# A change to a kernel

A Trainium2 kernel in raw Bass for eight cores. Each change is traced through the code before it is run; then its result is given, and at the end why.

## The inputs

From the reference program:

~~~python
D_MODEL = 1024
BATCH = 16
SEQ = 2048
DEPTH = 2
EPS = 1e-6
POOL_WINDOWS = (2, 4, 8, 16)
POOL_GROUPS = 4
POOL_DH = D_MODEL // 8
POOL_WIDTH = POOL_GROUPS * POOL_DH
CONV_WIDTH = D_MODEL // 2
CONV_K = 3
AB_IN = POOL_WIDTH + 3 * CONV_WIDTH
AB_OUT = POOL_WIDTH + CONV_WIDTH
SGU_CHUNK = 128
SGU_GROUPS = 4
SGU_DH = D_MODEL // 8
SGU_WIDTH = SGU_GROUPS * SGU_DH
SB_HEADS = 8
SB_DH = 64
SB_WIDTH = SB_HEADS * SB_DH
SB_BLOCK = 128
CD_IN = 2 * SGU_WIDTH + 3 * SB_WIDTH
CD_OUT = SGU_WIDTH + SB_WIDTH
D_FF = 4 * D_MODEL
N_AB = (DEPTH + 1) // 2
N_CD = DEPTH // 2
kernel_name = 'hybrid_pool_conv_sgu_stickbreak_trunk'
def setup_inputs(seed: int = 0) -> dict:
    key = jax.random.key(seed)
    ks = jax.random.split(key, 20)
    nrm = jax.random.normal
    f32 = jnp.float32
    res_scale = 1.0 / math.sqrt(2 * DEPTH)
    return {
        'x': nrm(ks[0], (BATCH, SEQ, D_MODEL), f32),
        'mix_norm_g': 1.0 + 0.01 * nrm(ks[1], (DEPTH, D_MODEL), f32),
        'mlp_norm_g': 1.0 + 0.01 * nrm(ks[2], (DEPTH, D_MODEL), f32),
        'ab_w_in': nrm(ks[3], (N_AB, D_MODEL, AB_IN), f32) * D_MODEL ** -0.5,
        'pool_w': nrm(ks[4], (N_AB, POOL_GROUPS, POOL_DH, POOL_DH), f32) * POOL_DH ** -0.5,
        'pool_scale': 1.0 + 0.02 * nrm(ks[5], (N_AB, POOL_GROUPS, POOL_DH), f32),
        'conv_w': nrm(ks[6], (N_AB, CONV_K, CONV_WIDTH), f32) * CONV_K ** -0.5,
        'conv_b': 0.01 * nrm(ks[7], (N_AB, CONV_WIDTH), f32),
        'ab_w_out': nrm(ks[8], (N_AB, AB_OUT, D_MODEL), f32) * AB_OUT ** -0.5 * res_scale,
        'cd_w_in': nrm(ks[9], (N_CD, D_MODEL, CD_IN), f32) * D_MODEL ** -0.5,
        'sgu_norm_g': 1.0 + 0.01 * nrm(ks[10], (N_CD, SGU_WIDTH), f32),
        'sgu_norm_b': 0.01 * nrm(ks[11], (N_CD, SGU_WIDTH), f32),
        'sgu_w': nrm(ks[12], (N_CD, SGU_GROUPS, SGU_CHUNK, SGU_CHUNK), f32) * SGU_CHUNK ** -0.5,
        'sgu_b': 1.0 + 0.01 * nrm(ks[13], (N_CD, SGU_GROUPS, SGU_CHUNK), f32),
        'cd_w_out': nrm(ks[14], (N_CD, CD_OUT, D_MODEL), f32) * CD_OUT ** -0.5 * res_scale,
        'mlp_w1': nrm(ks[15], (DEPTH, D_MODEL, D_FF), f32) * D_MODEL ** -0.5,
        'mlp_w2': nrm(ks[16], (DEPTH, D_FF, D_MODEL), f32) * D_FF ** -0.5 * res_scale,
        'final_norm_g': 1.0 + 0.01 * nrm(ks[17], (D_MODEL,), f32),
    }
~~~

## The kernel

This version passes the check below. Parts that the changes do not touch are left out, as marked.

~~~python
import contextlib
import numpy as np
import concourse.bass as bass
import concourse.mybir as mybir
from concourse.bass_utils import run_bass_kernel_spmd
F32 = mybir.dt.float32
BF16 = mybir.dt.bfloat16
AF = mybir.ActivationFunctionType
ALU = mybir.AluOpType
NCORES = 8
SEQ = 2048
D = 1024
NSEQ = 2
EPS = 1e-6
NEG = -30000.0
ENGS = ("pe", "act", "dve", "pool", "sp")
# ... lines 17 to 51 left out
    def __init__(self):
        self.w = None
        self.rs = []
class Op:
    __slots__ = ("eng", "fn", "deps", "dma", "dur", "lat", "nbytes", "idx", "late", "start", "end",
                 "sig", "chan", "val", "val2", "vc", "waits", "succ", "npend", "ready", "aset", "boost")
SEMLAT = 0.12
# ... lines 59 to 66 stand in the diff
    def alias(self, new, old):
        pend = []
        for t in old:
            if t.w is not None:
                pend.append(t.w)
            pend.extend(t.rs)
        pend = list(dict.fromkeys(pend))
        for t in new:
            t.rs = t.rs + pend
    def op(self, eng, fn, rd=(), wr=(), dur=0.1, dma=None, nbytes=0, lat=0.0, aset=None, boost=0.0):
        o = Op()
        o.boost = boost
        o.eng = eng
        o.fn = fn
        o.dma = dma
        o.dur = dur
        o.lat = lat
        o.nbytes = nbytes
        o.aset = aset
        o.idx = len(self.ops)
        o.sig = dma is not None
        deps = {}
        for t in rd:
            if t.w is not None:
                deps[t.w] = 1
        for t in wr:
            if t.w is not None:
                deps[t.w] = 1
            for r in t.rs:
                deps[r] = 1
        o.deps = list(deps)
        for t in rd:
            t.rs.append(o)
        for t in wr:
            t.w = o
            t.rs = []
        self.ops.append(o)
        return o
    def order(self):
# ... lines 106 to 120 left out
        for o in reversed(ops):
            extra = o.dur if o.eng == "pe" else o.dur * STRETCH + SLACK
            if o.dma is not None:
                extra += DMA_FIX + 2.0 * o.nbytes / 1e6 / DMA_RATE
            extra += o.lat
# ... lines 126 to 141 left out
        while len(out) < n:
            best = None
            for e in ENGS:
# ... lines 145 to 148 left out
                else:
                    continue
                if best is None or s < best[0]:
# ... lines 152 to 160 left out
            if o.aset is not None and o.aset != aset:
                if aset is not None:
# ... lines 163 to 165 left out
            end = s + d
            if o.dma is not None:
                dma_free = max(dma_free, s + d + 0.5) + o.nbytes / 1e6 / DMA_RATE
                end = dma_free + DMA_FIX
            end += o.lat
            o.end = end
# ... lines 172 to 177 stand in the diff
                    x.ready = r
                x.npend -= 1
                if x.npend == 0:
                    heap_push(ready[x.eng], (x.ready, x.idx))
        self.seq = out
        return out
    def place_waits(self):
# ... lines 185 to 187 left out
        by = {e: [] for e in ENGS}
        for o in self.seq:
            if o.dma is not None:
                g = gen.get(o.dma, 0) + 1
                gen[o.dma] = g
                o.chan = ("dma", o.dma)
# ... lines 194 to 201 left out
            for d in sorted(o.deps, key=lambda d: -d.end):
                if o.eng == "pe" and d.eng == "pe" and d.dma is None:
                    continue
                if c.get(d.chan, -1) >= d.val:
                    continue
# ... lines 207 to 212 left out
            o.waits = list(best.values())
# ... lines 214 to 216 left out
        self.by = by
        self.dma_keys = list(gen)
        for e in ENGS:
            k = 0
            for o in by[e]:
                if o.dma is None and o.sig:
                    k += 1
                    o.val2 = k
    def prepare(self, nc, st, finals):
        esem = {e: st.enter_context(nc.semaphore("s_" + e)) for e in ENGS}
        dsem = {k: st.enter_context(nc.semaphore("d_%d" % i)) for i, k in enumerate(self.dma_keys)}
        def semval(d):
            if d.dma is not None:
                return dsem[d.dma], 16 * d.val
            return esem[d.eng], d.val2
        def run(name, eng):
            for o in self.by[name]:
# ... lines 234 to 237 left out
                if o.dma is not None:
                    ins.then_inc(dsem[o.dma], 16)
                elif o.sig:
                    ins.then_inc(esem[name], 1)
        def wait_for(eng, d):
            s, v = semval(d)
            eng.wait_ge(s, v)
# ... lines 245 to 251 left out
class GOp:
    __slots__ = ("eng", "fn", "waits", "dma", "chan", "val", "sig", "vc", "idx", "val2")
class GSched:
# ... lines 255 to 259 left out
    def alias(self, new_lts, old_lts):
        pend = []
        for t in old_lts:
            if t.w is not None:
                pend.append(t.w)
            pend.extend(t.rs)
        for t in new_lts:
            t.rs = list(t.rs) + pend
    def op(self, eng, fn, reads=(), writes=(), dma_key=None):
        o = GOp()
        o.eng = eng
        o.fn = fn
        o.dma = dma_key is not None
        o.sig = o.dma
        o.idx = len(self.ops[eng])
        deps = []
        for t in reads:
            if t.w is not None:
# ... lines 278 to 283 left out
        waits = []
# ... lines 285 to 298 left out
        o.waits = list(best.values())
# ... lines 300 to 357 left out
def _prep_weights(inp):
# ... lines 359 to 401 left out
    cf = np.concatenate([
        gv, rc.reshape(128, 64),
        np.tile(inp["sgu_norm_g"][0].reshape(1, 512), (128, 1)),
        np.tile(inp["sgu_norm_b"][0].reshape(1, 512), (128, 1)),
        np.tile(inp["sgu_b"][0].reshape(1, 512), (128, 1)),
        np.full((128, 512), -0.5, np.float32),
# ... lines 408 to 419 left out
    sg = np.concatenate([wT, tril], axis=1).astype(np.float32)
    return dict(wblk=wblk, wmov=wmov, cf=cf, cb=cb, sg=sg)
def _prep_new(inp):
    def col(v, n):
        return v.reshape(n, 128).T
    cf = np.zeros((128, 144), np.float32)
# ... lines 426 to 437 left out
    bsb = np.ascontiguousarray(np.broadcast_to(inp["sgu_b"][0].reshape(1, 512), (128, 512))).astype(np.float32)
# ... lines 439 to 445 left out
class GeneralBuilder:
# ... lines 447 to 449 left out
        self.S = GSched(nc)
        self.xT, self.wblk, self.wmov, self.cf_d, self.cb_d, self.sg_d, self.oT = dram
# ... lines 452 to 457 left out
        self.blk_use = 0
        self.bank_rr = 0
    def sb(self, name, shape, dt, off=None):
# ... lines 461 to 463 left out
        nbytes = n * (4 if dt == F32 else 2)
        nbytes = (nbytes + 31) // 32 * 32
# ... lines 466 to 475 left out
        self.xn, _ = self.sb("xn", [128, 8, SEQ], BF16)
        self.mix, _ = self.sb("mix", [128, 8, SEQ], BF16)
        self.wring, _ = self.sb("wring", [128, GRING, 1024], BF16)
        self.cf, _ = self.sb("cfs", [128, 2176], F32)
        self.cb, _ = self.sb("cbs", [128, 1152], BF16)
        self.wmt, _ = self.sb("wmt", [128, 512], BF16)
        self.ms, _ = self.sb("ms", [128, 2, 512], F32)
# ... lines 483 to 519 left out
        self.sgst, o = self.sb("sgst", [128, 1024], F32, off=o)
# ... lines 521 to 577 left out
        self.S.alias([t for t in cur if t not in keep], old)
# ... lines 579 to 623 left out
        S = self.S
# ... lines 625 to 631 left out
    def load_x(self, s):
        for t in range(4):
            for c in range(8):
                ts = slice(t * 512, (t + 1) * 512)
                self.S.op("sp", (lambda c, ts: (lambda e: e.dma_start(
                    out=self.hT[:, c, ts], in_=self.xT[s, c * 128:(c + 1) * 128, ts])))(c, ts),
                          writes=[self.L_h[c][t]], dma_key=("h", c, t))
    def rmsnorm(self, gcol, final_seq=None):
        S = self.S
        hT, ms, cf = self.hT, self.ms, self.cf
# ... lines 642 to 647 left out
        for t in range(4):
# ... lines 649 to 655 left out
            S.op("act", (lambda bi, m: (lambda e: e.activation(out=ms[:, m, :], in_=self.bank_ap(bi), func=AF.Ln,
                                                               scale=1.0 / D, bias=cf[:, 60:61])))(bi, m),
                 reads=[self.L_bank[bi], self.L_cf], writes=[self.L_ms[m]])
            S.op("act", (lambda m: (lambda e: e.activation(out=ms[:, m, :], in_=ms[:, m, :], func=AF.Exp,
                                                           scale=-0.5)))(m),
# ... lines 661 to 687 left out
        S = self.S
# ... lines 689 to 709 left out
    def layer0(self):
        S = self.S
        cf = self.cf
# ... lines 713 to 735 left out
        for i in range(4):
# ... lines 737 to 772 left out
            while d < wdw:
                dst = (PX1, PX2)[k % 2]
# ... lines 775 to 797 left out
    def layer1(self):
        S = self.S
        cf = self.cf
# ... lines 801 to 812 left out
        bsb = cf[:, 1152:1664]
# ... lines 814 to 938 left out
    def att_item(self, a, ln, h, Tq, b, zi, avb):
        S = self.S
# ... lines 941 to 981 left out
        def st2():
            rd = L_q + L_k + [self.L_cb, L_Lp] + ([] if first else [L_Cs])
            S.op("pe", lambda pe: zmm(pe, True), reads=rd, writes=L_z)
# ... lines 985 to 1004 left out
    def build(self, st):
        self.blk_total = self.nseq * NBLK
        self.setup()
        for s in range(self.nseq):
            assert self.blk_use == s * NBLK
            self.load_x(s)
# ... lines 1011 to 1013 left out
        return self.S.prepare(st, final_waits=self.out_ops)
class Builder:
    def __init__(self, wseq=None):
        nc = self.nc = bass.Bass("TRN2", target_bir_lowering=False)
        self.S = Sched()
# ... lines 1019 to 1021 left out
        self.cf_d = nc.dram_tensor("cf", [128, 2176], F32, kind="ExternalInput").ap()
        self.cb_d = nc.dram_tensor("cb", [128, 1152], F32, kind="ExternalInput").ap()
        self.sg_d = nc.dram_tensor("sg", [128, 1024], F32, kind="ExternalInput").ap()
        self.ncf_d = nc.dram_tensor("ncf", [128, 144], F32, kind="ExternalInput").ap()
        self.bsb_d = nc.dram_tensor("bsb", [128, 512], F32, kind="ExternalInput").ap()
        self.ncb_d = nc.dram_tensor("ncb", [128, 1408], F32, kind="ExternalInput").ap()
        self.oT = nc.dram_tensor("oT", [NSEQ, D, SEQ], F32, kind="ExternalOutput").ap()
# ... lines 1029 to 1031 left out
        self.recording = wseq is None
        self.wseq = [] if wseq is None else wseq
        self.blk_next = 0
        self.blk_use = 0
        self.blk_free = 0
        self.rr = {}
        self.finals = []
        self.alloc()
    def sb(self, name, shape, dt, at=None):
# ... lines 1041 to 1043 left out
        nbytes = (n * (2 if dt == BF16 else 4) + 31) // 32 * 32
        if at is None:
            at = self.off
            self.off += nbytes
            assert self.off <= self.lim, (name, self.off)
        return self.nc.alloc_sbuf_tensor_at(name, list(shape), dt, offset=at), at, at + nbytes
    def alloc(self):
        nc = self.nc
        new = self.sb
        self.h = [new("h%d" % s, [128, 2, 8, 512], F32)[0] for s in range(2)]
        xn = [new("xn%d" % s, [128, 2, 8, 512], BF16) for s in range(2)]
        self.xn = [x[0] for x in xn]
        hid = [new("hid%d" % i, [128, 2, 8, 512], BF16) for i in range(2)]
        self.hid = [x[0] for x in hid]
        mx = [new("mix%d" % i, [128, 2, 8, 512], BF16) for i in range(2)]
        self.mx = [x[0] for x in mx]
        self.ring = new("ring", [128, RING, 1024], BF16)[0]
        self.Kh = [new("Kh%d" % s, [128, 4, 256], BF16)[0] for s in range(2)]
        self.Vh = [new("Vh%d" % s, [128, 2, 512], BF16)[0] for s in range(2)]
        self.cf = new("cfs", [128, 144], F32)[0]
        self.R = new("R", [128, 4, 128], F32)[0]
        self.cb = new("cbs", [128, 1408], BF16)[0]
# ... lines 1066 to 1072 stand in the diff
        self.prh = [new("prh%d" % s, [128, 4, 2], F32)[0] for s in range(2)]
        self.pah = [new("pah%d" % s, [128, 4, 16], F32)[0] for s in range(2)]
        self.AT = [new("AT%d" % i, [128, 6, 128], BF16)[0] for i in range(NAT)]
        self.st6 = new("st6", [128, 8, 8], F32)[0]
        at = mx[1][1]
        self.K, _, at = new("K", [128, 4, 1024], BF16, at=at)
        self.V, _, at = new("V", [128, 8, 512], BF16, at=at)
        at = hid[0][1]
        self.XB, _, at = new("XB", [128, 1024], F32, at=at)
        self.PR, _, at = new("PR", [128, 1026], F32, at=at)
        self.Y, _, at = new("Y", [128, 1024], F32, at=at)
        self.PA, _, at = new("PA", [128, 1040], F32, at=at)
        self.X1, _, at = new("X1", [128, 1040], F32, at=at)
        self.X2, _, at = new("X2", [128, 1040], F32, at=at)
# ... lines 1087 to 1093 stand in the diff
        self.stg = [[], []]
        for s in range(2):
            at = xn[s][1]
            for j in range(2):
                self.keep[s][j], _, at = new("keep%d%d" % (s, j), [128, 768], F32, at=at)
                self.C[s][j], _, at = new("C%d%d" % (s, j), [128, 768], F32, at=at)
                self.A[s][j], _, at = new("A%d%d" % (s, j), [128, 768], BF16, at=at)
            assert at <= xn[s][2]
            for j in range(8):
                self.stg[s].append(new("stg%d%d" % (s, j), [128, 512], F32, at=xn[s][1] + j * 2048)[0])
        self.t_h = [[[T() for c in range(8)] for t in range(2)] for s in range(2)]
        self.t_xn = [[[T() for c in range(8)] for t in range(2)] for s in range(2)]
        self.t_hid = [[[T() for c in range(8)] for t in range(2)] for i in range(2)]
        self.t_mx = [[[T() for c in range(8)] for t in range(2)] for i in range(2)]
# ... lines 1108 to 1110 left out
        self.t_cf, self.t_R, self.t_cb, self.t_wmt, self.t_fl, self.t_sg, self.t_ones = T(), T(), T(), T(), T(), T(), T()
        self.t_ms = [T(), T()]
# ... lines 1113 to 1127 left out
    def mx_all(self, i):
        return [x for t in self.t_mx[i] for x in t]
# ... lines 1130 to 1133 left out
    def kv_all(self):
        return [x for a in self.t_K for x in a] + self.t_V
    def att_all(self):
        return self.t_keep + self.t_C + self.t_A
    def bank(self, kind):
        l = BANKS[kind]
        i = self.rr.get(kind, 0)
        self.rr[kind] = i + 1
        return l[i % len(l)]
    def bap(self, i):
        return self.ps[i // 2][:, (i % 2) * 512:(i % 2) * 512 + 512]
    def prefetch(self):
        gate = [self.t_h[0][0][6]] if self.blk_use == 0 else []
        while not self.recording and self.blk_next < len(self.wseq) and self.blk_next < self.blk_free + RING:
            slot = self.blk_next % RING
            kind, b, j = self.wseq[self.blk_next]
            src = self.wblk[b] if kind == 0 else self.wmov[b][:, j * 1024:(j + 1) * 1024]
            self.S.op("pool", (lambda slot, src: (lambda e: e.dma_start(out=self.ring[:, slot, :], in_=src)))(slot, src),
                      rd=gate, wr=[self.t_ring[slot]], dur=0.55, dma=("ring", slot), nbytes=230000)
            self.blk_next += 1
    def take(self, key):
        if self.recording:
            self.wseq.append(key)
        self.prefetch()
        assert self.wseq[self.blk_use] == key
        slot = self.blk_use % RING
        self.blk_use += 1
        return slot
    def release(self):
        self.blk_free = self.blk_use
        self.prefetch()
    def mms(self, out, pairs, rd, wr, dur, skip=False):
# ... lines 1166 to 1172 left out
        return self.S.op("pe", fn, rd=rd, wr=wr, dur=dur)
    def acc(self, out, l, r, start, stop, rd, wr, dur=0.22):
        return self.S.op("pe", lambda e: e.matmul(out, lhsT=l, rhs=r, start=start, stop=stop), rd=rd, wr=wr, dur=dur)
    def act(self, out, in_, func, rd, wr, n, aset=None, **kw):
        return self.S.op("act", lambda e: e.activation(out=out, in_=in_, func=func, **kw), rd=rd, wr=wr,
                         dur=0.17 + n * 0.00083, aset=aset)
    def tt(self, eng, out, a, b, op, rd, wr, dur):
        return self.S.op(eng, lambda e: e.tensor_tensor(out=out, in0=a, in1=b, op=op), rd=rd, wr=wr, dur=dur)
    def stt(self, out, a, sc, b, op0, op1, rd, wr, dur=0.8, eng="dve"):
        return self.S.op(eng, lambda e: e.scalar_tensor_tensor(out=out, in0=a, scalar=sc, in1=b, op0=op0, op1=op1),
                         rd=rd, wr=wr, dur=dur)
    def ts(self, eng, out, a, s1, s2, op0, op1, rd, wr, dur):
        kw = {} if op1 is None else {"op1": op1}
        return self.S.op(eng, lambda e: e.tensor_scalar(out=out, in0=a, scalar1=s1, scalar2=s2, op0=op0, **kw),
                         rd=rd, wr=wr, dur=dur)
    def cp(self, eng, out, a, rd, wr, dur):
        return self.S.op(eng, lambda e: e.tensor_copy(out=out, in_=a), rd=rd, wr=wr, dur=dur)
    def proj(self, key, src, t_src, evac, tiles=(0, 1), fine=False):
        slot = self.take(key)
        tr = self.t_ring[slot]
        for t in tiles:
            bi = self.bank("g")
            if fine:
# ... lines 1196 to 1199 left out
                continue
            pairs = [(self.ring[:, slot, k * 128:(k + 1) * 128], src[:, t, k, :]) for k in range(8)]
            self.mms(self.bap(bi), pairs, [tr] + list(t_src[t]), [self.t_bank[bi]], MM8)
            evac(t, bi)
        self.release()
    def setup(self):
        S = self.S
        S.op("dve", lambda e: e.memset(self.ones[:], 1.0), wr=[self.t_ones], dur=0.1)
        S.op("sp", lambda e: e.dma_start(out=self.cf[:], in_=self.ncf_d), wr=[self.t_cf], dur=0.4, dma="cf", nbytes=73728,
             boost=1000.0)
        self.load_x(0, 0)
# ... lines 1211 to 1225 stand in the diff
        for g in range(4):
            self.stt(self.R[:, g, :], ba[:, g * 128:(g + 1) * 128], self.cf[:, 65 + g:66 + g], self.R[:, g, :],
                     ALU.mult, ALU.add, [self.t_bank[bi], self.t_cf, self.t_R], [self.t_R], 0.35)
    def load_x(self, s, p, tiles=(0, 1)):
        for t in tiles:
            for c in range(8):
                src = self.xT[s, c * 128:(c + 1) * 128, p * 1024 + t * 512:p * 1024 + (t + 1) * 512]
                self.S.op("sp", (lambda t, c, src: (lambda e: e.dma_start(out=self.h[s][:, t, c, :], in_=src)))(t, c, src),
                          wr=[self.t_h[s][t][c]], dur=0.45, dma=("h", s, t, c), nbytes=262144)
    def norm_tile(self, s, t, gcol, final=None, fine=False):
        S = self.S
        h, xn, th, tx = self.h[s], self.xn[s], self.t_h[s][t], self.t_xn[s][t]
        steps = []
        def squares(q):
            def f():
                r = range(q * 4, q * 4 + 4)
                self.act(xn[:, t, q * 4:q * 4 + 4, :], h[:, t, q * 4:q * 4 + 4, :], AF.Square,
                         [th[c] for c in r], [tx[c] for c in r], 2048)
            return f
        st = {}
        def sums():
            self.tt("dve", xn[:, t, 0:4, :], xn[:, t, 0:4, :], xn[:, t, 4:8, :], ALU.add, tx, tx[0:4], 1.22)
            self.tt("dve", xn[:, t, 0:2, :], xn[:, t, 0:2, :], xn[:, t, 2:4, :], ALU.add, tx[0:4], tx[0:2], 0.69)
            self.tt("dve", xn[:, t, 0, :], xn[:, t, 0, :], xn[:, t, 1, :], ALU.add, tx[0:2], tx[0:1], 0.43)
        def rstd():
            bi = self.bank("n")
            if fine:
                for c in range(8):
                    self.acc(self.bap(bi), self.ones[:], xn[:, t, c, :], c == 0, c == 7, [tx[c], self.t_ones], [self.t_bank[bi]])
            else:
                self.mms(self.bap(bi), [(self.ones[:], xn[:, t, 0, :])], [tx[0], self.t_ones], [self.t_bank[bi]], 0.3)
            m = self.rr.get("ms", 0) % 2
            self.rr["ms"] = m + 1
            st["m"] = m
            self.act(self.ms[m][:], self.bap(bi), AF.Ln, [self.t_bank[bi], self.t_cf], [self.t_ms[m]], 512, aset="ln",
                     scale=1.0 / D, bias=self.cf[:, 60:61])
            self.act(self.ms[m][:], self.ms[m][:], AF.Exp, [self.t_ms[m]], [self.t_ms[m]], 512, aset="ln", scale=-0.5)
        def apply(c0, c1):
            def f():
                m = st["m"]
                for c in range(c0, c1):
                    g = self.cf[:, gcol + c:gcol + c + 1]
                    if final is None:
                        self.stt(xn[:, t, c, :], h[:, t, c, :], g, self.ms[m][:], ALU.mult, ALU.mult,
                                 [th[c], self.t_ms[m], self.t_cf], [tx[c]])
# ... lines 1271 to 1276 stand in the diff
                        self.finals.append(S.op("sp", (lambda dst, j: (lambda e: e.dma_start(out=dst, in_=self.stg[s][j][:])))(dst, j),
# ... lines 1278 to 1284 stand in the diff
    def norm(self, s, gcol, final=None):
        return self.norm_tile(s, 0, gcol, final) + self.norm_tile(s, 1, gcol, final)
    def layer0_in(self, s, p, m, tiles=(0, 1), first=True, last=True):
        S = self.S
        mx, tm = self.mx[m], self.t_mx[m]
        xn, tx = self.xn[s], self.t_xn[s]
        cf = self.cf
        XB, PR, Y, PA, X1, X2, pb = self.XB, self.PR, self.Y, self.PA, self.X1, self.X2, self.pb
        t0 = tiles[0]
        W = 512 * len(tiles)
        fw = W / 1024.0
        fresh = p == 0 and t0 == 0
        more = p == 0 or tiles[-1] == 0
        def begin():
# ... lines 1299 to 1305 stand in the diff
                    bi = self.bank("pool")
                    c = (t - t0) * 512
                    self.mms(self.bap(bi), [(self.cb[:, 128 + g * 128:256 + g * 128], pb[:, c:c + 512])],
                             [self.t_cb, self.t_pb], [self.t_bank[bi]], 0.25)
                    self.act(mx[:, t, g, :], self.bap(bi), AF.Copy, [self.t_bank[bi], self.t_cf], [tm[t][g]], 512,
                             scale=cf[:, 40 + g:41 + g])
            return f
        def xb_step(i):
            def f():
                if i == 0:
                    begin()
                def ev(t, bi):
                    c = (t - t0) * 512
                    self.act(XB[:, c:c + 512], self.bap(bi), AF.Copy, [self.t_bank[bi]], [self.t_XB[t - t0]], 512)
                self.proj((0, 4 * i, 0), xn, tx, ev, tiles, fine=fresh and i == 0)
            return f
        def gc_step(i):
            def f():
                if fresh:
                    S.op("pool", lambda e: e.memset(PR[:, 0:2], 0.0), wr=[self.t_PR], dur=0.1)
                else:
                    self.cp("pool", PR[:, 0:2], self.prh[s][:, i, :], [self.t_prh[s][i]], [self.t_PR], 0.3)
                def ev(t, bi):
                    c = (t - t0) * 512
                    self.tt("dve", PR[:, 2 + c:514 + c], self.bap(bi), XB[:, c:c + 512], ALU.mult,
                            [self.t_bank[bi], self.t_XB[t - t0]], [self.t_PR], 0.69)
                self.proj((0, 4 * i + 1, 0), xn, tx, ev, tiles)
                w0, w1, w2 = (cf[:, 44 + k * 4 + i:45 + k * 4 + i] for k in range(3))
                b = cf[:, 56 + i:57 + i]
                self.act(Y[:, 0:W], PR[:, 2:2 + W], AF.Identity, [self.t_PR, self.t_cf], [self.t_Y], W, scale=w2, bias=b)
                self.stt(Y[:, 0:W], PR[:, 1:1 + W], w1, Y[:, 0:W], ALU.mult, ALU.add, [self.t_PR, self.t_Y, self.t_cf],
                         [self.t_Y], 0.15 + 1.15 * fw)
                self.stt(Y[:, 0:W], PR[:, 0:W], w0, Y[:, 0:W], ALU.mult, ALU.add, [self.t_PR, self.t_Y, self.t_cf],
                         [self.t_Y], 0.15 + 1.15 * fw)
                if more:
                    self.cp("pool", self.prh[s][:, i, :], PR[:, W:W + 2], [self.t_PR], [self.t_prh[s][i]], 0.35)
            return f
        def gb_step(i):
            def f():
                def ev(t, bi):
                    c = (t - t0) * 512
                    self.tt("dve", mx[:, t, 4 + i, :], self.bap(bi), Y[:, c:c + 512], ALU.mult,
                            [self.t_bank[bi], self.t_Y], [tm[t][4 + i]], 0.69)
                self.proj((0, 4 * i + 2, 0), xn, tx, ev, tiles)
                if i > 0:
                    pool_mm(4 - i)()
            return f
        def a_step(i):
            def f():
                g = 3 - i
                wdw = 2 ** (g + 1)
                if fresh:
                    S.op("pool", lambda e: e.memset(PA[:, 0:16], 0.0), wr=[self.t_PA[2]], dur=0.1)
                else:
                    self.cp("pool", PA[:, 0:16], self.pah[s][:, g, :], [self.t_pah[s][g]], [self.t_PA[2]], 0.37)
                def ev(t, bi):
                    c = (t - t0) * 512
                    self.act(PA[:, 16 + c:528 + c], self.bap(bi), AF.Copy, [self.t_bank[bi]], [self.t_PA[t - t0]], 512)
                self.proj((0, 4 * i + 3, 0), xn, tx, ev, tiles)
                tPA = self.t_PA[0:len(tiles)] + [self.t_PA[2]]
                src, tsrc = PA, tPA
                d = 1
                k = 0
                while d < wdw:
                    dst, td = ((X1, self.t_X1), (X2, self.t_X2))[k % 2]
                    k += 1
                    lo = 2 * d
                    self.tt("pool", dst[:, lo:16 + W], src[:, lo:16 + W], src[:, lo - d:16 + W - d], ALU.add, list(tsrc),
                            [td], 0.15 + 1.9 * fw)
                    src, tsrc = dst, [td]
                    d *= 2
                tmp, tt_ = ((X2, self.t_X2), (X1, self.t_X1))[(k - 1) % 2]
                self.stt(pb[:, 0:W], src[:, 16:16 + W], 1.0 / wdw, PA[:, 16:16 + W], ALU.mult, ALU.subtract,
                         list(tsrc) + tPA, [self.t_pb], 0.15 + 1.07 * fw)
                if fresh:
                    self.tt("dve", tmp[:, 16:32], src[:, 16:32], cf[:, 80 + g * 16:96 + g * 16], ALU.mult,
                            list(tsrc) + [self.t_cf], [tt_], 0.16)
                    self.tt("dve", pb[:, 0:16], tmp[:, 16:32], PA[:, 16:32], ALU.subtract, [tt_] + tPA,
                            [self.t_pb], 0.16)
                if more:
                    self.cp("pool", self.pah[s][:, g, :], PA[:, W:W + 16], tPA, [self.t_pah[s][g]], 0.35)
# ... lines 1387 to 1390 left out
        def end():
            pool_mm(0)()
            if last:
                S.alias(self.hid_all(0) + self.hid_all(1), self.conv_all())
        return steps, end
    def resid(self, s, c):
        def ev(t, bi):
            self.tt("dve", self.h[s][:, t, c, :], self.bap(bi), self.h[s][:, t, c, :], ALU.add,
                    [self.t_bank[bi], self.t_h[s][t][c]], [self.t_h[s][t][c]], 0.69)
        return ev
    def out_proj(self, s, l, m):
        base = 16 if l == 0 else 100
        return [(lambda c: (lambda: self.proj((0, base + c, 0), self.mx[m], self.t_mx[m], self.resid(s, c))))(c)
# ... lines 1404 to 1409 left out
            def f():
                if t == 0:
                    slots.append(self.take((0, base + q * 16 + 8 + c, 0)))
                slot = slots[c]
                bi = self.bank("g")
                pairs = [(self.ring[:, slot, k * 128:(k + 1) * 128], hd[:, t, k, :]) for k in range(8)]
                self.mms(self.bap(bi), pairs, [self.t_ring[slot]] + list(td[t]), [self.t_bank[bi]], MM8)
                self.resid(s, c)(t, bi)
                if t == 1:
                    self.blk_free += 1
                    self.prefetch()
            return f
        return [step(0, c) for c in range(8)], [step(1, c) for c in range(8)]
    def mlp(self, s, l):
        base = 24 if l == 0 else 108
        xn, tx = self.xn[s], self.t_xn[s]
        def up(q, j):
            def f():
                hd, td = self.hid[q % 2], self.t_hid[q % 2]
                def ev(t, bi):
                    tb = self.t_bank[bi]
                    self.act(self.bap(bi), self.bap(bi), AF.Relu, [tb], [tb], 450)
                    self.act(hd[:, t, j, :], self.bap(bi), AF.Square, [tb], [td[t][j]], 512)
                self.proj((0, base + q * 16 + j, 0), xn, tx, ev)
            return f
        def down(q, c):
            def f():
                self.proj((0, base + q * 16 + 8 + c, 0), self.hid[q % 2], self.t_hid[q % 2], self.resid(s, c))
# ... lines 1438 to 1442 left out
    def layer1_in(self, s, p):
        S = self.S
        mx, tm = self.mx[0], self.t_mx[0]
        xn, tx = self.xn[s], self.t_xn[s]
        cf = self.cf
# ... lines 1448 to 1450 left out
                def f():
                    if n == 0:
                        for j in range(4):
                            slots.append(self.take((1, which, j)))
                    t = n // 4
                    c0 = (n % 4) * 128
                    bi = self.bank("g")
                    pairs = [(xn[:, t, k, c0:c0 + 128], self.ring[:, slots[k // 2], (k % 2) * 512:(k % 2) * 512 + 512])
                             for k in range(8)]
                    self.mms(self.bap(bi), pairs, [self.t_ring[x] for x in slots] + tx[t], [self.t_bank[bi]], MM8)
                    evac(n, bi)
                    if n == 7:
                        self.release()
# ... lines 1464 to 1487 left out
        def gate(t, g):
            def f():
                bi = self.bank("n")
                tb = self.t_bank[bi]
                ba = self.bap(bi)
                def fn(pe):
                    ins = None
                    for n in range(4):
                        ins = pe.matmul(ba[:, n * 128:(n + 1) * 128], lhsT=self.vnb[:, t * 4 + n, g * 128:(g + 1) * 128],
                                        rhs=self.wmt[:, g * 128:(g + 1) * 128], start=True, stop=True, skip_group_check=True)
                    return ins
                S.op("pe", fn, rd=[self.t_vnb[t * 4 + n] for n in range(4)] + [self.t_wmt], wr=[tb], dur=0.3)
                b3 = ba.rearrange("p (n t) -> p n t", n=4)
                self.stt(b3, b3, cf[:, 61 + g:62 + g], self.R[:, g:g + 1, :].broadcast_to([128, 4, 128]), ALU.mult, ALU.add,
                         [tb, self.t_cf, self.t_R], [tb], 0.75)
                self.tt("dve", mx[:, t, g, :], ba, mx[:, t, g, :], ALU.mult, [tb, tm[t][g]], [tm[t][g]], 0.69)
# ... lines 1504 to 1519 left out
    def attention(self, s, p):
        S = self.S
        mx, tm = self.mx[0], self.t_mx[0]
# ... lines 1523 to 1530 left out
        def unit(a, t, qb):
            def f():
# ... lines 1533 to 1551 left out
                def fz(pe):
                    ins = None
                    for lo, hi, src in segs:
                        for hh in range(2):
                            hp = slice(hh * 64, hh * 64 + 64)
                            ins = pe.matmul(self.bap(zb[hh])[:, lo:hi], lhsT=mx[hp, t, 4 + a, qb * 128:(qb + 1) * 128],
# ... lines 1558 to 1560 left out
                S.op("pe", fz, rd=rk + [tm[t][4 + a]], wr=zt, dur=0.35)
                z2 = self.ps[zb[0] // 2][:].rearrange("p (b n) -> p b n", b=2)
                k2 = keep[:].rearrange("p (b n) -> p b n", b=2)
                self.act(k2[:, :, c0:384], z2[:, :, c0:384], AF.Sigmoid, zt, [tk], 2 * (384 - c0), aset="sig", scale=-0.125)
                if c0 == 0:
                    S.op("dve", lambda e: e.tensor_tensor_scan(out=C[:, ::-1], data0=keep[:, ::-1], data1=floor[:, ::-1],
                                                               initial=1.0, op0=ALU.mult, op1=ALU.max),
                         rd=[tk, self.t_cb], wr=[tC], dur=1.75)
                else:
                    for hh in range(2):
                        lo, hi = hh * 384 + c0, hh * 384 + 384
                        S.op("dve", (lambda lo, hi: (lambda e: e.tensor_tensor_scan(
                            out=C[:, lo:hi][:, ::-1], data0=keep[:, lo:hi][:, ::-1], data1=floor[:, lo:hi][:, ::-1],
                            initial=1.0, op0=ALU.mult, op1=ALU.max)))(lo, hi),
                             rd=[tk, self.t_cb], wr=[tC], dur=0.2 + 0.0021 * (hi - lo))
                C2 = C[:].rearrange("p (b n) -> p b n", b=2)
                A2 = A[:].rearrange("p (b n) -> p b n", b=2)
                if gi > 2:
                    self.nfl = self.rr.get("fl", 0)
                    self.rr["fl"] = self.nfl + 2
                    fo = self.flags[:, self.nfl:self.nfl + 2].rearrange("p (b n) -> p b n", b=2)
                    self.cp("pool", fo, C2[:, :, 0:1], [tC], [self.t_fl], 0.5)
                self.tt("dve", A2[:, :, c0:383], C2[:, :, c0 + 1:384], C2[:, :, c0:383], ALU.subtract, [tC], [tA],
# ... lines 1584 to 1586 left out
                S.op("sp", lambda e: e.dma_start_transpose(out=self.AT[ai][:], in_=A[:]), rd=[tA], wr=[self.t_AT[ai]],
                     dur=1.4, dma=("AT", ai), nbytes=300000, lat=1.2)
# ... lines 1589 to 1603 left out
                S.op("pe", fv, rd=rv + [self.t_AT[ai]], wr=[self.t_bank[pb]], dur=0.4)
                if qb == 3:
                    self.cp("dve", mx[:, t, 4 + a, :], self.bap(pb), [self.t_bank[pb]], [tm[t][4 + a]], 0.69)
# ... lines 1607 to 1612 left out
        def end():
# ... lines 1614 to 1616 left out
            S.alias(self.xn_all(s), self.att_all())
        steps.append(end)
        return steps
    def weave(self, main, side, upto=1.0, after=0.0):
        n = len(main)
        m = len(side)
        done = 0
        for i, f in enumerate(main):
            f()
            x = ((i + 1) / n - after) / (upto - after)
            want = min(m, max(0, int(m * x + 1e-9)))
            while done < want:
                side[done]()
                done += 1
        for g in side[done:]:
            g()
    def program(self):
        self.setup()
        for p in range(2):
            if p == 0:
                for f in self.norm_tile(0, 0, 0, fine=True):
                    f()
                ma, ea = self.layer0_in(0, 0, 0, (0,), True, False)
# ... lines 1640 to 1651 stand in the diff
                           + self.norm_tile(1, 0, 0) + self.norm_tile(1, 1, 0))
                l0()
                ma, ea = self.layer0_in(1, 1, 1, (0,), True, False)
                mb, eb = self.layer0_in(1, 1, 1, (1,), False, True)
                self.weave(ma[:8] + self.out_proj(0, 0, 0) + ma[8:], [])
                ea()
                self.weave(mb, self.norm(0, 8))
                eb()
            self.weave(self.mlp(0, 0), [])
            self.weave(self.out_proj(1, 0, 1), self.norm(0, 16))
            i0, e0 = self.layer1_in(0, p)
            self.weave(i0, self.norm(1, 8), upto=0.7)
            e0()
            self.weave(self.mlp(1, 0), self.attention(0, p), upto=0.75)
            self.weave(self.out_proj(0, 1, 0), self.norm(1, 16))
            i1, e1 = self.layer1_in(1, p)
# ... lines 1668 to 1676 stand in the diff
                side = self.norm(0, 32, final=1)
            self.weave(self.mlp(1, 1)[:56], side)
            d0, d1 = self.down_tiles(1, 1, 3)
            self.weave(d0, [])
            if p == 0:
                self.weave(d1, self.norm_tile(1, 0, 32, final=0) + [lambda: self.load_x(1, 1, (0,))])
            else:
                self.weave(d1, self.norm_tile(1, 0, 32, final=1))
        for f in self.norm_tile(1, 1, 32, final=1, fine=True):
            f()
        self.flag()
    def flag(self):
        S = self.S
        n = self.rr["fl"]
        t2, t3, t4 = T(), T(), T()
        S.op("dve", lambda e: e.tensor_reduce(out=self.fl2[:, 0:1], in_=self.flags[:, 0:n], axis=mybir.AxisListType.X, op=ALU.max),
             rd=[self.t_fl], wr=[t2], dur=0.4)
# ... lines 1694 to 1696 left out
        self.flag_op = self.cp("dve", self.fl4[:, 0:1], self.bap(bi)[:, 0:1], [self.t_bank[bi]], [t4], 0.1)
        self.flag_op.sig = True
    def build(self):
        nc = self.nc
        S = self.S
        S.order()
        S.place_waits()
        with contextlib.ExitStack() as st:
            run, wait_for = S.prepare(nc, st, self.finals)
            gbar = st.enter_context(nc.semaphore("gbar"))
            dram = (self.xT, self.wblk, self.wmov, self.cf_d, self.cb_d, self.sg_d, self.oT)
            general = GeneralBuilder(nc, dram, self.ps).build(st)
            block = st.enter_context(nc.Block())
# ... lines 1710 to 1720 stand in the diff
                        eng.wait_ge(gbar, 1)
                        general(name, eng)
                return f
            block.tensor(body("pe"))
            block.scalar(body("act"))
            block.vector(body("dve"))
            block.gpsimd(body("pool"))
            block.sync(body("sp"))
# ... lines 1729 to 1736 left out
def kernel(**inputs):
# ... lines 1738 to 1750 left out
    res = run_bass_kernel_spmd(nc, in_maps, core_ids=list(range(NCORES)))
    out = np.empty((NCORES * NSEQ, SEQ, D), np.float32)
    for c in range(NCORES):
        out[c * NSEQ:(c + 1) * NSEQ] = res.results[c]["oT"].transpose(0, 2, 1)
    return out
~~~

## The check

Each version is built for the chip and then run in the instruction-level simulator with its race detector on. The run must end, and the outputs must be finite and agree with the reference within bounds. A version can fail by a data race, a semaphore race, a deadlock, NaN or inf, wrong values, a read of memory that it has not written, or a refusal by the build. The simulator fills memory that was never written with NaN and refuses most reads of bytes that still belong to an earlier tile. The race detector takes semaphore waits and drains, with what follows from them, as order. Queue order serves between TensorE's matmuls and transposes, except in the row-tile case below; on another engine it does not order a compute instruction's write after an earlier compute instruction's read, whatever the distance. It also counts as data races, when nothing orders them, two engines on one PSUM bank and 32-partition quadrant, reads included; two matmuls from different row tiles of one tiling mode into one bank and quadrant; and two Pool instructions in which different Q7 cores both read or both write the same 16 partitions, the cores being counted from each operand's start partition. A wait on an engine's compute instruction covers its earlier compute instructions. Most reads of SBUF or PSUM bytes last written under another tensor's name are refused, padding included.

## Change 1, to the kernel above

~~~diff
--- before.py
+++ after.py
@@ -59,8 +59,10 @@
 SLACK = 0.3
 STRETCH = 1.3
 MARGIN = 0.6
+DMARGIN = 5.0
+AMARGIN = 1.5
 DMA_FIX = 2.8
-DMA_RATE = 0.25
+DMA_RATE = 0.23
 class Sched:
     def __init__(self):
         self.ops = []
@@ -172,6 +174,8 @@
             out.append(o)
             for x in o.succ:
                 r = end + SEMLAT
+                if o.dma is not None and x.dma is None and o.eng == "sp":
+                    r += DMARGIN if o.lat == 0.0 else AMARGIN
                 if x.eng == "pe":
                     r = end if e == "pe" else r + MARGIN
                 if r > x.ready:
@@ -1066,7 +1070,7 @@
         self.wmt = new("wmt", [128, 512], BF16)[0]
         self.ones = new("ones", [128, 128], BF16)[0]
         self.ms = [new("ms%d" % i, [128, 512], F32)[0] for i in range(2)]
-        self.flags = new("flags", [128, 256], F32)[0]
+        self.flags = new("flags", [128, 208], F32)[0]
         self.fl2 = new("fl2", [128, 8], F32)[0]
         self.fl3 = new("fl3", [128, 2], BF16)[0]
         self.fl4 = new("fl4", [128, 2], mybir.dt.int32)[0]
@@ -1087,7 +1091,7 @@
         self.pb, _, at = new("pb", [128, 1024], BF16, at=at)
         assert at <= hid[1][2]
         self.vnb = new("vnb", [128, 8, 512], BF16, at=hid[1][1])[0]
-        self.sgst = new("sgst", [128, 1024], F32, at=mx[1][1])[0]
+        self.sgst = new("sgst", [128, 1024], F32)[0]
         self.keep = [[None, None], [None, None]]
         self.C = [[None, None], [None, None]]
         self.A = [[None, None], [None, None]]
@@ -1211,15 +1215,14 @@
         self.prefetch()
         S.op("pool", lambda e: e.dma_start(out=self.cb[:], in_=self.ncb_d), rd=[self.t_h[0][1][7]], wr=[self.t_cb], dur=0.55,
              dma="cb", nbytes=300000)
-        S.op("sp", lambda e: e.dma_start(out=self.sgst[:], in_=self.sg_d), wr=[self.t_sg], dur=0.4, dma="sg", nbytes=524288)
-        S.op("sp", lambda e: e.dma_start(out=self.R[:].rearrange("p g t -> p (g t)"), in_=self.bsb_d), wr=[self.t_R],
-             dur=0.4, dma="bsb", nbytes=262144)
         for i in range(NAT):
             S.op("pool", (lambda i: (lambda e: e.memset(self.AT[i][:], 0.0)))(i), wr=[self.t_AT[i]], dur=0.75)
     def setup2(self):
         S = self.S
+        S.op("sp", lambda e: e.dma_start(out=self.sgst[:], in_=self.sg_d), wr=[self.t_sg], dur=0.4, dma="sg", nbytes=524288)
+        S.op("sp", lambda e: e.dma_start(out=self.R[:].rearrange("p g t -> p (g t)"), in_=self.bsb_d), wr=[self.t_R],
+             dur=0.4, dma="bsb", nbytes=262144)
         self.tt("dve", self.wmt[:], self.sgst[:, 0:512], self.sgst[:, 512:1024], ALU.mult, [self.t_sg], [self.t_wmt], 0.7)
-        S.alias(self.mx_all(1), [self.t_sg])
         bi = self.bank("n")
         self.mms(self.bap(bi), [(self.ones[:], self.wmt[:])], [self.t_ones, self.t_wmt], [self.t_bank[bi]], 0.3)
         ba = self.bap(bi)
@@ -1271,6 +1274,13 @@
                     else:
                         j = t * 4 + c % 4
                         tw = tx[2 * (c % 4):2 * (c % 4) + 2]
+                        if fine:
+                            self.tt("pool" if c % 3 == 2 else "dve", h[:, t, c, :], h[:, t, c, :], self.ms[m][:], ALU.mult,
+                                    [th[c], self.t_ms[m]], [th[c]], 1.05 if c % 3 == 2 else 0.72)
+                            dst = self.oT[s, c * 128:(c + 1) * 128, final * 1024 + t * 512:final * 1024 + (t + 1) * 512]
+                            self.finals.append(S.op("act" if c % 2 else "sp", (lambda dst, c: (lambda e: e.dma_start(
+                                out=dst, in_=h[:, t, c, :])))(dst, c), rd=[th[c]], dur=0.4, dma=("out", s, j), nbytes=262144))
+                            continue
                         self.stt(self.stg[s][j][:], h[:, t, c, :], g, self.ms[m][:], ALU.mult, ALU.mult,
                                  [th[c], self.t_ms[m], self.t_cf], tw, dur=0.86)
                         dst = self.oT[s, c * 128:(c + 1) * 128, final * 1024 + t * 512:final * 1024 + (t + 1) * 512]
@@ -1278,7 +1288,12 @@
                                                 rd=tw, dur=0.4, dma=("out", s, j), nbytes=262144))
             return f
         def square(c):
-            return lambda: self.act(xn[:, t, c, :], h[:, t, c, :], AF.Square, [th[c]], [tx[c]], 512)
+            def f():
+                self.act(xn[:, t, c, :], h[:, t, c, :], AF.Square, [th[c]], [tx[c]], 512)
+                if final is not None:
+                    self.act(h[:, t, c, :], h[:, t, c, :], AF.Copy, [th[c], self.t_cf], [th[c]], 512,
+                             scale=self.cf[:, gcol + c:gcol + c + 1])
+            return f
         if fine:
             return [square(c) for c in range(8)] + [rstd, apply(0, 4), apply(4, 8)]
         return [squares(0), squares(1), sums, rstd, apply(0, 4), apply(4, 8)]
@@ -1299,7 +1314,7 @@
             if first:
                 S.alias(self.conv_all(), self.hid_all(0) + self.hid_all(1))
                 if m == 1:
-                    S.alias(self.mx_all(1), self.kv_all() + [self.t_sg])
+                    S.alias(self.mx_all(1), self.kv_all())
         def pool_mm(g):
             def f():
                 for t in tiles:
@@ -1640,12 +1655,13 @@
                 mb, eb = self.layer0_in(0, 0, 0, (1,), False, True)
                 self.weave(ma, self.norm_tile(0, 1, 0), upto=0.5)
                 ea()
-                self.weave(mb, [self.setup2, lambda: self.load_x(1, 0)] + self.norm(1, 0))
+                self.weave(mb, [lambda: self.load_x(1, 0)] + self.norm(1, 0))
                 eb()
                 m1, l1 = self.layer0_in(1, 0, 1)
                 self.weave(m1[:8] + self.out_proj(0, 0, 0), [])
                 self.weave(m1[8:], self.norm(0, 8))
                 l1()
+                self.setup2()
             else:
                 m0, l0 = self.layer0_in(0, 1, 0)
                 self.weave(m0, self.norm_tile(1, 1, 32, final=0) + [lambda: self.load_x(1, 1, (1,))]
@@ -1668,9 +1684,9 @@
             self.weave(i1, self.norm(0, 24), upto=0.7)
             e1()
             m = self.mlp(0, 1)
-            self.weave(m[:32], self.attention(1, p), upto=0.85)
+            self.weave(m[:40], self.attention(1, p), upto=0.75)
             self.weave(self.out_proj(1, 1, 0), [])
-            self.weave(m[32:], self.norm(1, 24), upto=0.5)
+            self.weave(m[40:], self.norm(1, 24), upto=0.5)
             if p == 0:
                 side = self.norm(0, 32, final=0) + [lambda: self.load_x(0, 1)] + self.norm(0, 0)
             else:
@@ -1710,11 +1726,11 @@
             def body(name):
                 def f(eng):
                     run(name, eng)
+                    wait_for(eng, self.flag_op)
+                    far = eng.value_load(self.fl4[0:1, 0:1])
                     if name == "sp":
                         for d in self.finals:
                             wait_for(eng, d)
-                    wait_for(eng, self.flag_op)
-                    far = eng.value_load(self.fl4[0:1, 0:1])
                     with eng.If(far != 0):
                         if name == "sp":
                             eng.sem_inc(gbar, 1)
~~~

### Trace

**Step 1. Hunks in order.**
- Constants: `DMARGIN`, `AMARGIN` are new and `DMA_RATE` is lowered. They feed the list scheduler's time estimates.
- `order`: adds a margin to `x.ready` after sp DMAs.
- `flags`: 256 to 208 columns.
- `sgst`: leaves `mx[1][1]` for its own 4096 bytes per partition.
- `setup`/`setup2`: the `sg` and `bsb` DMAs move into `setup2`, and the alias of `mx_all(1)` on `t_sg` goes.
- `apply`: a fine final branch multiplies `h` in place on dve or pool and stores `h` from sp or act under key `("out", s, j)`.
- `square`: with `final`, a Copy with scale g into `h`.
- `begin`: the alias loses `t_sg`.
- `program`: `setup2` runs after `l1()`, and the mlp split moves from 32 to 40 with `upto=0.75`.
- `body`: the flag wait and `value_load` come before the waits on `finals`.

**Step 2. Can the new time constants break order?**
They alter only `r`, hence `x.ready`. An op still enters the heap only when `x.npend == 0`, so `out` stays topological, and waits come from `o.deps`. No cycle can arise from a different estimate.

**Step 3. Does `flags` with 208 columns hold every write?**
Each unit with `gi > 2` takes two columns: `self.rr["fl"] = self.nfl + 2`. Lines 1523 to 1530 and 1533 to 1551 are left out. With 4 values of a, 2 tiles and 4 query blocks, an attention call has 32 units. If gi is the global block, p=0 has gi 3..7, so 5*4 = 20 units, and p=1 has 8*4 = 32. Per sequence that is 52, for two sequences 104, and 104*2 = 208. The last write is columns 206:208, and `tensor_reduce` reads `0:n` with n = 208. It fits exactly.

**Step 4. Space.**
`sgst` adds 1024*4 = 4096 bytes and `flags` gives back 48*4 = 192, so growth is 3904 bytes. RING, NAT and `self.lim` are on left-out lines and the total cannot be formed. The assert in `sb` would catch an overflow; nothing printed shows one.

**Step 5. Who writes sgst, R and wmt before their readers?**
In `setup2` the `sg` DMA writes `t_sg`, then the dve multiply reads `[self.t_sg]` and writes `t_wmt`. The `bsb` DMA writes `t_R`, then the four `stt` read and write `t_R`. `gate` reads `t_wmt` and `t_R` and is built by `layer1_in(0, p)`, after `self.setup2()`. The ones matrix is written in `setup`. The dropped aliases protected bytes shared by `sgst` and `mx[1]`; now they share none, and K/V keep `self.kv_all()`. This closes.

**Step 6. The mlp split.**
`m[:40]` and `m[40:]` still run the same list in the same order. Ring keys are recorded by the same program, so `assert self.wseq[self.blk_use] == key` holds. `attention(1, p)` puts keep, C and A into xn[1], while `mlp(0, 1)` reads xn[0]. `out_proj(1, 1, 0)` still follows attention. Deps on hid, banks and h follow the trackers. No new sharing appears.

**Step 7. Values in the fine final tile.**
The only call with both `fine` and `final` is `norm_tile(1, 1, 32, final=1, fine=True)`. For each c, Square reads h and writes xn. Then Copy writes g*h into h. Copy's `wr=[th[c]]` finds Square in `t.rs`, and `place_waits` exempts only pe from same-engine waits, so the write waits for the read. `rstd` sums the eight unscaled squares, and the multiply gives g*h*rstd. The scale operand is a [128,1] pointer, as the ACTIVATE form allows. The first call, `norm_tile(0, 0, 0, fine=True)`, has `final` None and skips the Copy. The values are right.

**Step 8. Operands of the new multiply.**
h and ms are both SBUF F32 [128,512], so Pool touches no PSUM. c = 2 and 5 go to pool, the rest to dve. All 128 partitions start at 0, so core k works on its own 16 partitions. Different c are different bytes. The store reads `th[c]`, whose last writer is the multiply. No data race is found here.

**Step 9. Can two stores share one semaphore in flight?**
With t = 1, `j = t * 4 + c % 4` gives 4,5,6,7,4,5,6,7 for c = 0..7. So c and c+4 use the same key and thus the same `dsem`. Formerly the second `stt` wrote `tw`, which the first DMA had read (`rd=tw`). The second store could therefore be issued only after the first had completed. The new branch has `rd=[th[c]]`, a different tracker for c and c+4, and never touches `tw`. The multiply for c = 4 depends on `th[4]` and `t_ms[m]`, not on the store of c = 0.

Numbers for `("out", 1, 4)`: the stores with final=0 on tile 1 are generations 1 and 2, reaching 32. In the last tile c = 0 is generation 3 (48) and c = 4 is generation 4 (64). Both are issued from sp because both c are even. For c = 1 and 5 both are issued from act. The dve multiplies are about 0.7 apart in the scheduler's model and a store takes over 2.8, so both are in flight together.

**Step 10. Who waits on the lower value?**
`semval` returns `16 * d.val`. `self.finals` holds all eight stores, and sp runs `for d in self.finals: wait_for(eng, d)`. It therefore waits `wait_ge(dsem, 48)` for generation 3 while generation 4 may already be adding. The Trainium skill's DMA page says that completion is not FIFO per issuing engine, and that two DMAs in flight on one semaphore let a wait pass on the other's increments. So increments of either store can meet the wait for 48. The later wait for 64 covers both stores, so the data is safe in the end, but the earlier wait is ambiguous. Lines 194 to 201 and 234 to 237 are left out; no printed line adds a dependency between generations of one key.

**Step 11. Does the moved flag wait help or hurt?**
Every engine waits for `flag_op` and loads fl4. The sp waits on `finals` still precede `eng.sem_inc(gbar, 1)`, so the general path cannot overwrite h before the stores land. The lower waits of step 10 remain, whichever way the branch goes. Moving the flag wait ahead does not make sp observe generation 3 before issuing generation 4, because all stores are issued inside `run(name, eng)`.

**Step 12. Weighing.**
Space cannot be formed, and values, moved reads and flags close. The remaining fault is the reuse of four output semaphores by unordered pairs of stores in the last tile, with a wait on the lower count. It arises on every ordinary schedule, since nothing orders the pairs. The forecast is a semaphore race on an `("out", 1, 4..7)` semaphore; the doubt is whether left-out code serialises generations, or whether the detector tolerates the lower wait.

Verdict before the run: it fails with a semaphore race (chance of passing: 27 in 100).

### Result

The version failed with a semaphore race.

~~~text
SemaphoreRace: SP (I-57226) waits for semaphore $169 d_64 >= 48, which can be met by Activation (I-37429) (incremented it to 48) and also by Activation (I-37431) (incremented it to 64): on hardware the wait may pass after either.
~~~

## Trying a fix

Steps 9 and 10 found this: 48 and 64 on `d_64` are generations 3 and 4 of one odd-c pair, stored from act. Each store needs a semaphore free of unordered increments; `("h", s, t, c)` is distinct per c and idle after its load, so no store is serialised.

~~~diff
--- before.py
+++ after.py
@@ -1280,5 +1280,5 @@
                             dst = self.oT[s, c * 128:(c + 1) * 128, final * 1024 + t * 512:final * 1024 + (t + 1) * 512]
                             self.finals.append(S.op("act" if c % 2 else "sp", (lambda dst, c: (lambda e: e.dma_start(
-                                out=dst, in_=h[:, t, c, :])))(dst, c), rd=[th[c]], dur=0.4, dma=("out", s, j), nbytes=262144))
+                                out=dst, in_=h[:, t, c, :])))(dst, c), rd=[th[c]], dur=0.4, dma=("h", s, t, c), nbytes=262144))
                             continue
                         self.stt(self.stg[s][j][:], h[:, t, c, :], g, self.ms[m][:], ALU.mult, ALU.mult,
~~~

The eight last stores use eight keys. Loads bring each to 16 and 32; the store, ordered after the second load through `th[c]`, brings it to 48, the count that `finals` waits for. Earlier waits for 16 or 32 are safe because the store follows the increments they count. No semaphore and no byte is added. The risk is a left-out line that treats `h` keys specially, or a second fault hidden so far; both look small. Chance of passing: 88 in 100.

The patched version passed the check.

The run confirms that the eight last stores no longer share a count in flight, and that no left-out line gives the `h` keys a meaning that breaks this; it was not run on a chip. The patch cures the fault. It adds no order and no semaphore, and keeps the in-place stores on two queues. Adding `wr=tw` to the store would also order each pair, but would give up their overlap.

## Why change 1 failed

The rule behind the message: a wait for a count must not be one that can also be met by an increment that it does not count and that is ordered neither after the wait nor after the increments it counts. The Trainium skill's DMA page agrees that two DMAs in flight on one semaphore can fill each other's count. Before the change the second `stt` wrote `tw`, which the first store read (`rd=tw`), so it waited for that store; the `continue` skips this protection.

On a chip (not run) the outputs should be safe: sp also waits for 64, the sum of all four stores' increments, before it finishes or raises `gbar`. Only the checker objects.

The trace in hindsight. The forecast was right and reached the real cause. Step 9 decided it, by pairing c with c+4 under one key and noticing that the new branch never touches `tw`; step 10 supplied the wait on the lower count. One sentence in step 2 is too narrow: `DMA_RATE` also enters `extra`, `dma_free` and `end`, so the changed constants do not alter only `r`. Its conclusion stands, because an op is still pushed only when `x.npend == 0`. Step 3 assumed what `gi` means, so its 208 rests on that; step 4 left the SBUF total open, and steps 7 and 10 leaned on partly unseen `place_waits` and `run` lines. The result settles the doubt in step 12: no unseen line serialises the generations, and the detector does not tolerate the lower wait. That the build reached simulation also settles the space question. The patched version passed, so the change hid no second fault that this check finds.

To carry over. When a DMA store moves from a recycled staging buffer to unshared source bytes, check whether its semaphore key still repeats: the buffer's reuse dependency may have been all that ordered the later store's increments after those that a wait on the lower count counts.
